# A change to a kernel

A Trainium2 kernel in Tile. Each change is traced through the code before it is run; then its result is given, and at the end why.

## The reference

~~~python
import math
import jax, jax.numpy as jnp
from jax import lax
import numpy as np
D_MODEL = 1024
BATCH = 1
SEQ = 2048
DEPTH = 1
MEM_LEN = 256
ATT_WIDTH = D_MODEL // 2
HEAD_DIM = 64
N_ATT_HEADS = ATT_WIDTH // HEAD_DIM
CONV_WIDTH = D_MODEL - ATT_WIDTH
CONV_K = 3
DILATED_PATTERNS = ((128, 1), (512, 4), (2048, 16))
N_MEM_HEADS = 4
MEM_HEAD_DIM = D_MODEL // N_MEM_HEADS
D_FF = 4 * D_MODEL
NORM_EPS = 1e-6
NEG_INF = -1e30
IN_COLS = 3 * ATT_WIDTH + 3 * CONV_WIDTH
kernel_name = "hybrid_dilated_attn_shortconv_block"
def rms_norm(x, g):
    xf = x.astype(jnp.float32)
    y = xf * lax.rsqrt(jnp.mean(xf * xf, axis=-1, keepdims=True) + NORM_EPS)
    return (y * g.astype(jnp.float32)).astype(x.dtype)
def dilated_window_attention(q, k, v, window, dilation):
    b, s, h, e = q.shape
    steps = window // dilation
    span = steps * dilation
    s_pad = -(-s // span) * span
    nb = s_pad // span
    pad = ((0, 0), (0, s_pad - s), (0, 0), (0, 0))
    def blocks(t):
        return jnp.pad(t, pad).reshape(b, nb, steps, dilation, h, e)
    def with_prev(t):
        prev = jnp.pad(t, ((0, 0), (1, 0), (0, 0), (0, 0), (0, 0), (0, 0)))[:, :-1]
        return jnp.concatenate([prev, t], axis=2)
    qb = blocks(q)
    kk = with_prev(blocks(k))
    vv = with_prev(blocks(v))
    scale = 1.0 / math.sqrt(e)
    scores = jnp.einsum('bnqrhe,bnkrhe->bnrhqk', qb, kk).astype(jnp.float32) * scale
    i = jnp.arange(steps)[:, None]
    j = jnp.arange(2 * steps)[None, :]
    band = (j >= i) & (j <= i + steps)
    has_prev = (jnp.arange(nb) > 0)[:, None, None]
    valid = band[None] & (has_prev | (j[None] >= steps))
    scores = jnp.where(valid[None, :, None, None], scores, NEG_INF)
    lse = jax.nn.logsumexp(scores, axis=-1)
    p = jnp.exp(scores - lse[..., None]).astype(v.dtype)
    o = jnp.einsum('bnrhqk,bnkrhe->bnqrhe', p, vv)
    o = o.reshape(b, s_pad, h, e)[:, :s]
    lse = jnp.transpose(lse, (0, 1, 4, 2, 3)).reshape(b, s_pad, h)[:, :s]
    return o, lse
def short_gated_conv(bg, cg, xc, conv_w):
    u = cg * xc
    up = jnp.pad(u, ((0, 0), (CONV_K - 1, 0), (0, 0)))
    s = u.shape[1]
    conv = sum(up[:, tap:tap + s] * conv_w[tap] for tap in range(CONV_K))
    return bg * conv
def hybrid_mixer(h, w_in, conv_w, g_attn_out, g_conv_out, w_out):
    b, s, _ = h.shape
    proj = h @ w_in
    q, k, v, bg, cg, xc = jnp.split(proj, 6, axis=-1)
    q = q.reshape(b, s, N_ATT_HEADS, HEAD_DIM)
    k = k.reshape(b, s, N_ATT_HEADS, HEAD_DIM)
    v = v.reshape(b, s, N_ATT_HEADS, HEAD_DIM)
    outs, lses = [], []
    for window, dilation in DILATED_PATTERNS:
        o, lse = dilated_window_attention(q, k, v, window, dilation)
        outs.append(o)
        lses.append(lse)
    mix_w = jax.nn.softmax(jnp.stack(lses, axis=0), axis=0)
    attn = jnp.einsum('pbsh,pbshe->bshe', mix_w, jnp.stack(outs, axis=0).astype(jnp.float32))
    attn = attn.astype(h.dtype).reshape(b, s, ATT_WIDTH)
    conv = short_gated_conv(bg, cg, xc, conv_w)
    merged = jnp.concatenate([rms_norm(attn, g_attn_out), rms_norm(conv, g_conv_out)], axis=-1)
    return merged @ w_out
def memory_cross_attention(h, mem_n, w_q_mem, w_kv_mem, w_o_mem):
    b, s, _ = h.shape
    q = (h @ w_q_mem).reshape(b, s, N_MEM_HEADS, MEM_HEAD_DIM)
    kv = mem_n @ w_kv_mem
    k, v = jnp.split(kv, 2, axis=-1)
    k = k.reshape(b, MEM_LEN, N_MEM_HEADS, MEM_HEAD_DIM)
    v = v.reshape(b, MEM_LEN, N_MEM_HEADS, MEM_HEAD_DIM)
    scores = jnp.einsum('bshe,bmhe->bhsm', q, k).astype(jnp.float32) / math.sqrt(MEM_HEAD_DIM)
    p = jax.nn.softmax(scores, axis=-1).astype(v.dtype)
    o = jnp.einsum('bhsm,bmhe->bshe', p, v).reshape(b, s, D_MODEL)
    return o @ w_o_mem
def squared_relu_mlp(h, w_up, w_down):
    a = jax.nn.relu(h @ w_up)
    return (a * a) @ w_down
def setup_inputs(seed: int = 0) -> dict:
    key = jax.random.key(seed)
    ks = jax.random.split(key, 17)
    f32 = jnp.float32
    def dense(k, fan_in, shape, gain=1.0):
        return jax.random.normal(k, shape, f32) * (gain * fan_in ** -0.5)
    def gain(k, n):
        return 1.0 + 0.02 * jax.random.normal(k, (n,), f32)
    return {
        "x": jax.random.normal(ks[0], (BATCH, SEQ, D_MODEL), f32),
        "mem": jax.random.normal(ks[1], (BATCH, MEM_LEN, D_MODEL), f32),
        "g_mix": gain(ks[2], D_MODEL),
        "w_in": dense(ks[3], D_MODEL, (D_MODEL, IN_COLS)),
        "conv_w": dense(ks[4], CONV_K, (CONV_K, CONV_WIDTH)),
        "g_attn_out": gain(ks[5], ATT_WIDTH),
        "g_conv_out": gain(ks[6], CONV_WIDTH),
        "w_out": dense(ks[7], D_MODEL, (D_MODEL, D_MODEL), 0.5),
        "g_xattn": gain(ks[8], D_MODEL),
        "g_mem": gain(ks[9], D_MODEL),
        "w_q_mem": dense(ks[10], D_MODEL, (D_MODEL, D_MODEL)),
        "w_kv_mem": dense(ks[11], D_MODEL, (D_MODEL, 2 * D_MODEL)),
        "w_o_mem": dense(ks[12], D_MODEL, (D_MODEL, D_MODEL), 0.5),
        "g_mlp": gain(ks[13], D_MODEL),
        "w_up": dense(ks[14], D_MODEL, (D_MODEL, D_FF)),
        "w_down": dense(ks[15], D_FF, (D_FF, D_MODEL), 0.5),
        "g_final": gain(ks[16], D_MODEL),
    }
def reference(x, mem, g_mix, w_in, conv_w, g_attn_out, g_conv_out, w_out,
              g_xattn, g_mem, w_q_mem, w_kv_mem, w_o_mem,
              g_mlp, w_up, w_down, g_final):
    for _ in range(DEPTH):
        x = x + hybrid_mixer(rms_norm(x, g_mix), w_in, conv_w, g_attn_out, g_conv_out, w_out)
        x = x + memory_cross_attention(rms_norm(x, g_xattn), rms_norm(mem, g_mem),
                                       w_q_mem, w_kv_mem, w_o_mem)
        x = x + squared_relu_mlp(rms_norm(x, g_mlp), w_up, w_down)
    return rms_norm(x, g_final)
_drawn_inputs = setup_inputs
def setup_inputs(seed=0):
    import zlib
    import numpy as np
    out = dict(_drawn_inputs(seed))
    spreads = {}
    factors = {'g_mix': 3.424,
     'g_attn_out': 8.0,
     'g_conv_out': 8.0,
     'g_xattn': 8.0,
     'g_mem': 8.0,
     'g_mlp': 4.941,
     'g_final': 2.866}
    for name, (base, spread) in spreads.items():
        noise = np.random.default_rng([zlib.crc32(name.encode()), seed]).standard_normal(out[name].shape)
        drawn = base * np.exp(spread * noise) if base else spread * noise
        out[name] = __import__('jax').numpy.asarray(drawn.astype(out[name].dtype))
    for name, factor in factors.items():
        out[name] = (out[name] * factor).astype(out[name].dtype)
    return out
~~~

## The kernel

This version passes the check below. Parts that the changes do not touch are left out, as marked.

~~~python
import concourse.bass as bass
from concourse import mybir
F32 = mybir.dt.float32
F32R = mybir.dt.float32r
AF = mybir.ActivationFunctionType
OP = mybir.AluOpType
AX = mybir.AxisListType
PSUM = bass.MemoryType.PSUM
T, D, FF, J = 2048, 1024, 4096, 256
KC = D // 128
NTB = T // 512
HT = 1024
EPS = 1e-6
NEG = -1e30
NPAGE, NW, NS = 20, 6, 10
def f(ap):
    return ap.bitcast(F32)
class Later:
    def __init__(self):
        self.t, self.n, self.todo = 0, 0, []
    def at(self, d, fn, *args):
        self.todo.append((self.t + d, self.n, fn, args))
        self.n += 1
    def tick(self):
        self.t += 1
        due = sorted(x for x in self.todo if x[0] <= self.t)
        self.todo = [x for x in self.todo if x[0] > self.t]
        for _, _, fn, args in due:
            fn(*args)
    def flush(self):
        while self.todo:
            self.tick()
def body(tc, a, out):
    with tc.manual_schedule():
        _body(tc, a, out)
def _body(tc, a, out):
    nc = tc.nc
    pe, dve, act, pool, sp = nc.tensor, nc.vector, nc.scalar, nc.gpsimd, nc.sync
    cp = tc.alloc_tile_pool(name="const", bufs=1)
    dp = tc.alloc_tile_pool(name="dram", bufs=1, space=bass.MemoryType.DRAM)
    mp = tc.alloc_tile_pool(name="main", bufs=1)
    pp = tc.alloc_tile_pool(name="psum", bufs=1, space=PSUM)
    lt = Later()
    later, tick = lt.at, lt.tick
    def page(shape, dt=F32):
        return mp.tile(shape, dt, name="pg", tag="pg", bufs=NPAGE)
    def w4(shape, dt=F32):
        return mp.tile(shape, dt, name="w4", tag="w4", bufs=NW)
    def s2(shape, dt=F32):
        return mp.tile(shape, dt, name="s2", tag="s2", bufs=NS)
    def bank(shape=(128, 512)):
        return pp.tile(list(shape), F32, name="ps", tag="ps", bufs=8)
    def const(name, shape):
        t = cp.tile(shape, F32, name=name)
        sp.dma_start(t, a[name])
        return t
    vd = dp.tile([3, T, 512], F32, name="vd")
    qkd = dp.tile([4, 4, 128, T], F32, name="qkd")
    bgd = dp.tile([NTB, 128, 4, 512], F32, name="bgd")
    ud = dp.tile([2, 128, 4, 512], F32, name="ud")
    cvd = dp.tile([4, 128, T], F32, name="cvd")
    atd = dp.tile([4, 128, T], F32, name="atd")
    x1d = dp.tile([KC, 128, T], F32, name="x1d")
    aqd = dp.tile([2, 2, 128, 4, 512], F32, name="aqd")
    wbd = dp.tile([2, 2, 128, 4, 512], F32, name="wbd")
    ptd = dp.tile([2, 2, 2, 128, 4, 512], F32, name="ptd")
    x2d = dp.tile([KC, 128, T], F32, name="x2d")
    memd = dp.tile([128, KC, J], F32, name="memd")
    mzd = dp.tile([4, 2, 3, 2, T], F32, name="mzd")
    btd = dp.tile([4, 3, 2, T], F32, name="btd")
    def split(hi, lo, src, eng=None):
        act.activation(hi, src, AF.Copy)
        (eng or dve).tensor_tensor(lo, src, f(hi), OP.subtract)
    def mm3(ps, items):
        n = len(items)
        for i, (wh, wl, xh, xl) in enumerate(items):
            pe.matmul(ps, wh, xh, start=i == 0, stop=False)
            pe.matmul(ps, wh, xl, start=False, stop=False)
            pe.matmul(ps, wl, xh, start=False, stop=i == n - 1)
    def rsqrt(dst, src, n, width):
        tmp = cp.tile([128, 32], F32, name="tmp", bufs=2)
        ms, s, r, t = (tmp[:, i * n:(i + 1) * n] for i in range(4))
        dve.tensor_scalar(ms, src, 1.0 / width, EPS, OP.mult, OP.add)
        act.activation(s, ms, AF.Sqrt)
        dve.reciprocal(r, s)
        dve.tensor_tensor(t, r, r, OP.mult)
        dve.tensor_tensor(t, t, ms, OP.mult)
        dve.tensor_scalar(t, t, -0.5, 1.5, OP.mult, OP.add)
        dve.tensor_tensor(dst, r, t, OP.mult)
    def rows(acc, to=None):
        n = acc.shape[1] // 128
        if to is None:
            to = cp.tile([128, 4], F32, name="rsum", bufs=3)[:, :n]
        tp = bank()[:, :n * 128]
        for j in range(n):
            pe.transpose(tp[:, j * 128:j * 128 + 128], acc[:, j * 128:j * 128 + 128], ident)
        dve.tensor_reduce(to, tp.rearrange("p (j c) -> p j c", c=128), op=OP.add, axis=AX.X)
        return to
    def rows_pe(acc):
        st = bank()
        n = acc.shape[1] // 128
        for j in range(n):
            pe.matmul(st[:, j:j + 1], acc[:, j * 128:j * 128 + 128], ones, start=True, stop=True)
        return st[:, :n]
    def bcast(r):
        rb = bank()
        n = r.shape[1]
        for j in range(n):
            pe.transpose(rb[:, j * 128:j * 128 + 128], r[:, j:j + 1].to_broadcast([128, 128]), ident)
        return rb[:, :n * 128]
    def rvec():
        return cp.tile([128, 8], F32, name="rvec", bufs=4)
    def addsq(acc, c, eng=None):
        if acc is None:
            acc = s2([128, c.shape[1]])
            act.activation(acc, c, AF.Square)
            return acc
        sq = s2([128, c.shape[1]])
        act.activation(sq, c, AF.Square)
        (eng or pool).tensor_tensor(acc, acc, sq, OP.add)
        return acc
    class Weights:
        def __init__(self, srcs, deep):
            self.srcs, self.deep, self.raw, self.hl = srcs, deep, {}, {}
        def load(self, i):
            if i >= len(self.srcs) or i in self.raw:
                return
            i -= i % 2
            t = page([128, 2, KC, 128])
            for j in range(2):
                self.raw[i + j] = t[:, j]
                sp.dma_start(t[:, j], self.srcs[i + j].rearrange("p (k c) -> p k c", k=KC))
        def split(self, i):
            if i < len(self.srcs) and i not in self.hl:
                self.load(i)
                self.hl[i] = w4([128, KC, 128], F32R), w4([128, KC, 128], F32R)
                for j, e in enumerate((dve if i else pool, pool)):
                    split(*(t_[:, 4 * j:4 * j + 4] for t_ in (*self.hl[i], self.raw[i])), e)
        def get(self, i):
            for d in range(2 + self.deep):
                self.split(i + d)
            for d in range(2, 7):
                self.load(i + d)
            return self.hl[i]
    order = (1, 2, 6, 7, 4, 5, 3)
    QUAD = [(0, 0), (0, 1), (1, 0), (1, 1)]
    DST = {1: (0, 0), 2: (0, 0), 6: (0, 1), 7: (1, 1), 4: (1, 0), 5: (1, 1), 3: (0, 1)}
    DONE = (2, 4, 5, 3)
    KIND = dict(enumerate(["vg", "ux", "qk"] * 2 + [None] * 2 + ["w", "w", "s", "s", "o", "o"] + ["up", "down"] * 8, -2))
    NS_ = len(KIND) - 2
    KEEP = {g: kd in ("ux", "qk", "up") or g == 1 for g, kd in KIND.items()}
    BQ = {g: {} for g in KIND}
    WQ, WP, OP_, S2_, TS, C = {}, {}, {}, {}, {}, {}
    LOOK = 4
    WHOLE = {(g, p) for g in range(-2, 12) if KIND[g] and (g == -2) for p in ((4, 5) if g == -2 else (2, 4))}
    bk, pss, OUT = {}, {}, {}
    WSUM = ({3: (-2, -1, 4, 5), 2: (-2, -1, 4, 5), 1: (14, 15, 16, 17), 4: (18, 19, 20, 21)},
            {3: (-2, -1, 2, 4), 2: (-2, 0, 3, 5), 1: (10, 13, 14, 17), 4: (18, 19, 20, 21)})
    OSUM = ({3: (0, 1, 2, 3), 2: (0, 1, 2, 3), 4: (6, 7, 8, 9), 1: (10, 11, 12, 13)},
            {3: (7, 7, 8, 8), 4: (11, 11, 12, 12), 1: (15, 15, 16, 16)})
    def w_load(g, i, j):
        WQ[g, i, j] = t_ = page([128, 4, 512])
        kd = KIND[g]
        if kd == "s":
            for m in range(4):
                t0 = g % 2 * HT + i * 512 + m * 128
                sp.dma_start(t_[:, m].rearrange("p (k c) -> p k c", k=4),
                             x1d[4 * j:4 * j + 4, :, t0:t0 + 128].rearrange("k p c -> p k c"))
        elif kd == "o":
            sp.dma_start(t_, wbd[i, j])
        else:
            src, r = {"vg": ("w_in", 0), "ux": ("w_in", 8), "qk": ("w_in", 16), "w": ("w_out", 0)}.get(kd, ("w_" + kd, (g - 12) // 2 % 4 * 8))
            if kd == "w":
                j = 1 - j
            sp.dma_start(t_, a[src][r + 4 * i:r + 4 * i + 4, :, j * 512:j * 512 + 512].rearrange("m p c -> p m c"))
    def w_src(g, p, m):
        return S2_[m] if p in (6, 3) else WQ[g, *{1: (0, 0), 2: (0, 1), 7: (0, 0), 4: (1, 1), 5: (1, 0)}[p]][:, m]
    def w_hi(n):
        g, r = divmod(n, 28)
        p, m = order[r // 4], r % 4
        if (g, p) in WHOLE:
            return
        src = w_src(g, p, m)
        if KIND[g] == "vg" and m > 1:
            WP[n] = t_ = page([128, 2, 4, 256], F32R) if m == 2 else WP[n - 1]
            hi, lo = (t_[:, l, :, m % 2 * 128:m % 2 * 128 + 128] for l in range(2))
            src = src.rearrange("p (k c) -> p k c", k=4)
        else:
            WP[n] = t_ = w4([128, 2, 4, 128], F32R)
            hi, lo = (t_[:, l].rearrange("p k c -> p (k c)") for l in range(2))
        act.activation(hi, src, AF.Copy)
        WP["lo", n] = lo, src, hi
    def w_lo(n, eng):
        if (n // 28, order[n % 28 // 4]) in WHOLE:
            return
        lo, src, hi = WP.pop(("lo", n))
        eng.tensor_tensor(lo, src, f(hi), OP.subtract)
    def w_sum(g, i, m):
        a11, a12, a21, a22 = (WQ[g, i_, j][:, m] for i_, j in QUAD)
        eng = pool if g == 6 and m > 1 else dve
        if i == 3:
            eng.tensor_tensor(a11, a11, a21, OP.subtract)
        if i == 2:
            S2_[m] = s2([128, 512])
            eng.tensor_tensor(S2_[m], a22, a11, OP.subtract)
        if i == 1:
            dve.tensor_tensor(a21, a21, a22, OP.add)
        if i == 4:
            dve.tensor_tensor(S2_[m], a12, S2_[m], OP.subtract)
    def o_sum(g, i, k):
        b11, b12, b21, b22 = (BQ[g][q][:, k] for q in QUAD)
        if g == -2:
            x, kx, y, op, to = {3: (b22, 4, b12, OP.subtract, b12), 2: (b11, 0, b12, OP.add, b11),
                                4: (b21, 4, b11, OP.subtract, b21), 1: (b22, 4, b11, OP.subtract, b11)}[i]
            dve.scalar_tensor_tensor(to, x, g_mix[:, kx + k:kx + k + 1], y, op0=OP.mult, op1=op)
            return
        if KEEP[g]:
            x, y, op = {3: (b12, b11, OP.subtract), 4: (b21, b12, OP.subtract), 1: (b22, b12, OP.subtract)}[i]
            to = TS[g, i, k] = s2([128, 512])
        else:
            x, y, op, to = {3: (b22, b12, OP.subtract, b12), 2: (b11, b12, OP.add, b11),
                            4: (b21, b11, OP.subtract, b21), 1: (b22, b11, OP.subtract, b11)}[i]
        dve.tensor_tensor(to, x, y, op)
    def o_src(g, p, k):
        if KEEP[g] and p in (7, 4, 5):
            return TS[g, {7: 3, 4: 4, 5: 1}[p], k]
        q = ({1: (0, 0), 2: (1, 0), 6: (0, 1), 3: (1, 1)} if KEEP[g] else
             {1: (0, 0), 2: (1, 0), 6: (0, 0), 7: (0, 1), 4: (1, 0), 5: (0, 0), 3: (1, 1)})[p]
        return BQ[g][q][:, k]
    def o_hi(o, k):
        g, r = divmod(o, 7)
        p = order[r]
        if (g, p) in WHOLE:
            return
        if k == 0:
            OP_[o] = [page([128, 4, 512], F32R) for l in range(2)]
        src = o_src(g, p, k)
        hi, lo = (OP_[o][l][:, k] for l in range(2))
        gk = {1: k, 2: 4 + k, 3: 4 + k}.get(p) if g == -2 else None
        if gk is None:
            act.activation(hi, src, AF.Copy)
        else:
            act.activation(hi, src, AF.Copy, scale=g_mix[:, gk:gk + 1])
        OP_["lo", o, k] = lo, src, hi, gk
    def o_lo(o, k, eng):
        if (o // 7, order[o % 7]) in WHOLE:
            return
        lo, src, hi, gk = OP_.pop(("lo", o, k))
        if gk is None:
            eng.tensor_tensor(lo, src, f(hi), OP.subtract)
        else:
            eng.scalar_tensor_tensor(lo, src, g_mix[:, gk:gk + 1], f(hi), op0=OP.mult, op1=OP.subtract)
    plan, post = {}, {}
    def put(n, *job):
        plan.setdefault(n, []).append(job)
    def after(n, *job):
        post.setdefault(n, []).append(job)
    def w_eng(n):
        g = n // 28
        if g == -2:
            return dve if n in (V0 + 13, V0 + 15, V0 + 17) else pool
        return dve if n % 4 == 1 and (KIND[g] in ("ux", "up", "down") and g != 19 or g == 10) else pool
    steps = [n for n in range(-56, NS_ * 28) if KIND[n // 28]]
    W0, V0 = 6 * 28, -56
    def w_at(n):
        if W0 <= n < W0 + 4:
            return W0 + (-2, -1, 0, 0)[n - W0], W0 + (-1, 0, 0, 1)[n - W0]
        if V0 + 8 <= n < V0 + 12:
            return (V0 + 7 + (n - V0 - 8) // 2,) * 2
        return n - LOOK, n - LOOK + 1
    def o_at(n, k):
        if n == V0:
            return n - 4, n - 4
        if n == V0 + 8:
            return (V0 + 6 + k // 2,) * 2
        return n - 4 + k // 2, n - 3 + k // 2
    for n in steps:
        put(w_at(n)[0], w_hi, n)
        if n % 4 == 0:
            for k in range(4):
                put(o_at(n, k)[0], o_hi, n // 4, k)
    put(V0 + 4, lambda: x_half())
    for n in steps:
        put(w_at(n)[1], w_lo, n, w_eng(n))
        if n % 4 == 0:
            for k in range(4):
                put(o_at(n, k)[1], o_lo, n // 4, k, dve)
    for g in KIND:
        if KIND[g]:
            for fn, tab in ((w_sum, WSUM[KEEP[g]]), (o_sum, OSUM[KEEP[g]])):
                for i, ds in tab.items():
                    for m, d in enumerate(ds):
                        if g == 6 and i in (2, 3):
                            d = (1, 2, 4, 5)[m] if fn is w_sum else (3, 3, 4, 4)[m]
                        if g == -2 and i in (2, 3):
                            d = (6 if fn is w_sum else 5) + m // 2
                        if g == -2 and fn is o_sum and i == 4:
                            d = 8 + m
                        put(28 * g + d, fn, g, i, m)
        if KIND[g] and g + 1 < NS_ and KIND[g + 1]:
            for d, q in ((13, (0, 0)), (19, (1, 1)), (21, (1, 0)), (22, (0, 1))):
                after(28 * g + d, w_load, g + 1, *q)
    def ahead(n):
        for fn, *args in plan.pop(n, ()):
            fn(*args)
    def behind(n):
        for fn, *args in post.pop(n, ()):
            fn(*args)
    def done(n):
        g, r = divmod(n, 28)
        OUT[KIND[g]](g, order[r // 4], r % 4, pss.pop(n))
    def step(n, prev=True):
        if prev:
            done(n - 1)
        ahead(n)
        pss[n] = mlp_mm(n)
        behind(n)
        tick()
    def mlp_mm(n, cols=slice(0, 512), mid=None):
        r = n % 28
        p, m = order[r // 4], r % 4
        if cols.start == 0:
            if p in (1, 2, 5):
                bk[p, m] = bank()
        ps = bk[{6: 1, 7: 1, 4: 1, 3: 5}.get(p, p), m][:, cols]
        if (n // 28, p) in WHOLE:
            return whole_mm(n, p, m, ps)
        wt, o = WP[n], OP_[n // 4]
        if KIND[n // 28] == "vg" and m > 1:
            for t in range(2):
                ts = slice((2 * m - 4 + t) * 128, (2 * m - 3 + t) * 128)
                for k in range(4):
                    for j, (l, x) in enumerate(((0, 0), (0, 1), (1, 0))):
                        pe.matmul(ps[:, t * 256:t * 256 + 256], o[x][:, k, ts], wt[:, l, k],
                                  start=t == k == j == 0 and p in (1, 2, 5), stop=k == 3 and j == 2, skip_group_check=True)
            return ps
        for k in range(4):
            for j, (l, x) in enumerate(((0, 0), (0, 1), (1, 0))):
                pe.matmul(ps, wt[:, l, k], o[x][:, k, cols], start=k == 0 and j == 0 and p in (1, 2, 5),
                          stop=k == 3 and j == 2, skip_group_check=True)
            if mid and k == 1:
                mid()
        return ps
    def whole_mm(n, p, m, ps):
        g = n // 28
        for t in range(2 if KIND[g] == "vg" and m > 1 else 1):
            for k in range(4):
                x, to = o_src(g, p, k), ps
                w = w_src(g, p, m)[:, k * 128:k * 128 + 128]
                if KIND[g] == "vg" and m > 1:
                    b = 2 * m - 4 + t
                    qi = {2: (0, 1), 4: (1, 1), 5: (1, 0)}[p]
                    w, x = x[:, b * 128:b * 128 + 128], WQ[g, *qi][:, 2:4, k * 128:k * 128 + 128]
                    to = ps[:, t * 256:t * 256 + 256].rearrange("p (j c) -> p j c", j=2)
                pe.matmul(to, w, x, start=t == k == 0 and p in (1, 2, 5), stop=k == 3, skip_group_check=True)
        return ps
    def half(hf, j):
        return slice(hf * HT + j * 512, hf * HT + j * 512 + 512)
    acc_ = {}
    def square(key, y, eng):
        sq = s2([128, 512])
        act.activation(sq, y, AF.Square)
        if key not in acc_:
            acc_[key] = sq
        else:
            later(1, eng.tensor_tensor, acc_[key], acc_[key], sq, OP.add)
    def dma(dst, src):
        sp.dma_start(dst, src)
    XH = [{}, {}]
    BQ.update({-1: XH[0], 0: XH[0], 1: XH[1], 2: XH[1], 3: XH[1]})
    XR, rx, rbx = BQ[-2], {}, {}
    def h_load(to, hf, i, j):
        to[i, j] = page([128, 4, 512])
        sp.dma_start(to[i, j], a["xT"][:, 4 * i:4 * i + 4, half(hf, j)])
    WQ[-2, 0, 0] = page([128, 4, 512])
    XR[0, 0] = page([128, 4, 512])
    g_mix = cp.tile([128, KC], F32, name="g_mix")
    sp.dma_start(WQ[-2, 0, 0][:, 0], a["w_in"][0, :, :512])
    for k in range(4):
        sp.dma_start(XR[0, 0][:, k], a["xT"][:, k, :512])
        if k == 0:
            sp.dma_start(g_mix, a["g_mix"])
    for m in range(1, 4):
        sp.dma_start(WQ[-2, 0, 0][:, m], a["w_in"][m, :, :512])
    ones = cp.tile([128, 1], F32, name="ones")
    dve.memset(ones, 1.0)
    dummy = cp.tile([128, 1], F32, name="dummy")
    act.activation(dummy, ones, AF.Sqrt)
    WQ[-2, 0, 1] = page([128, 4, 512])
    sp.dma_start(WQ[-2, 0, 1][:, 0], a["w_in"][0, :, 512:])
    h_load(XR, 0, 1, 0)
    for m in range(1, 4):
        sp.dma_start(WQ[-2, 0, 1][:, m], a["w_in"][m, :, 512:])
    h_load(XR, 0, 0, 1)
    h_load(XR, 0, 1, 1)
    w_load(-2, 1, 0)
    WQ[-2, 1, 1] = page([128, 4, 512])
    for m in range(4):
        sp.dma_start(WQ[-2, 1, 1][:, m], a["w_in"][4 + m, :, 512:])
    ident = const("ident", [128, 128])
    g_ac = const("g_ac", [128, KC])
    g_x = const("g_xattn", [128, KC])
    g_mem = const("g_mem", [128, KC])
    g_mlp = const("g_mlp", [128, KC])
    g_fin = const("g_final", [128, KC])
    cw = const("conv_w", [128, 4, 3])
    r1 = cp.tile([128, 16], F32, name="r1")
    r1s = cp.tile([128, 16], F32, name="r1s")
    ss2 = cp.tile([128, 16], F32, name="ss2")
    rc = cp.tile([128, 16], F32, name="rc")
    X01 = XR[0, 1]
    def x_half():
        XR[0, 1] = page([128, 4, 512])
        for k in range(4):
            act.activation(XR[0, 1][:, k], X01[:, k], AF.Copy, scale=g_mix[:, k:k + 1])
    def h_sq(hf, i, j, k):
        x = XH[1][i, j] if hf else X01 if (i, j) == (0, 1) else XR[i, j]
        square(("x", hf, j), x[:, k], pool)
    def h_rows(hf, j):
        st = rows(acc_["x", hf, j])
        rx[hf, j] = rvec()
        rsqrt(rx[hf, j][:, :4], st, 4, D)
    def h_rb(hf, j):
        rbx[hf, j] = s2([128, 512])
        act.activation(rbx[hf, j], bcast(rx[hf, j][:, :4]), AF.Copy)
    def h_scale(hf, i, j, k):
        x = XH[hf][i, j][:, k]
        dve.scalar_tensor_tensor(x, x, g_mix[:, 4 * i + k:4 * i + k + 1], rbx[hf, j], op0=OP.mult, op1=OP.mult)
    def h_sum(hf, k):
        b11, b12, b21, b22 = (XH[hf][q][:, k] for q in QUAD)
        dve.tensor_tensor(b12, b22, b12, OP.subtract)
        dve.tensor_tensor(b12, b11, b12, OP.add)
    def store_v(b, i, vs):
        a_, rr = divmod(b, 4)
        cs = slice(i * 256, i * 256 + 256)
        sp.dma_start(vd[2, b * 128:b * 128 + 128, cs], vs)
        sp.dma_start(vd[1].rearrange("(n rr a u) c -> rr a n u c", n=4, rr=4, a=4)[rr, a_][:, :, cs], vs)
        sp.dma_start(vd[0].rearrange("(n r u) c -> r n u c", n=16, r=16)[b][:, :, cs], vs)
    def vg_out(g, p, m, ps):
        i, j = DST[p]
        if (g, i, j) not in C:
            C[g, i, j] = page([128, 4, 512])
        c = C[g, i, j][:, m]
        if p in (1, 6, 7, 4):
            act.activation(c, ps, AF.Copy)
        else:
            dve.tensor_tensor(c, ps, c, OP.add)
        if p in DONE:
            later(9 if g < 0 and p == 2 else 1, vg_done, g, i, j, m)
    def vg_done(g, i, j, m):
        hf = (g + 2) // 3
        c = C[g, i, j]
        if m < 2:
            if hf == 0:
                dve.tensor_tensor(c[:, m], c[:, m], rbx[0, j], OP.mult)
            if m == 1:
                later(1, dma, bgd[2 * hf + j, :, 2 * i:2 * i + 2], c[:, 0:2])
            return
        for t in range(2):
            b = 2 * m - 4 + t
            vs = c[:, m, t * 256:t * 256 + 256]
            if hf == 0:
                act.activation(vs, vs, AF.Copy, scale=rx[0, j][:, b:b + 1])
            later(1, store_v, hf * 8 + j * 4 + b, i, vs)
    for i, j, ds in ((0, 0, (2, 2, 3, 3)), (1, 0, (6, 6, 7, 7)), (1, 1, (8, 8, 9, 9)), (0, 1, (10, 10, 11, 11))):
        for k in range(4):
            after(V0 + ds[k], h_sq, 0, i, j, k)
    for d, fn, j in ((10, h_rows, 0), (11, h_rb, 0), (13, h_rows, 1), (14, h_rb, 1)):
        after(V0 + d, fn, 0, j)
    for hf, n, q in ((0, V0, {(0, 0): 12, (1, 0): 16, (1, 1): 19, (0, 1): 21}),
                     (1, 0, {(0, 0): 5, (1, 0): 7, (1, 1): 15, (0, 1): 17})):
        for (i, j), d in q.items():
            after(n + d, h_load, XH[hf], hf, i, j)
        for i, j, ds in ((0, 0, (17, 18, 19, 20)), (1, 0, (21, 22, 23, 24)), (1, 1, (26, 26, 27, 27)), (0, 1, (28, 28, 29, 30))):
            for k in range(4):
                after(n + ds[k], h_scale, hf, i, j, k)
        for k in range(4):
            after(n + 29 + k, h_sum, hf, k)
    for i, j, d in ((0, 0, 8), (1, 0, 10), (1, 1, 18), (0, 1, 20)):
        for k in range(4):
            after(d + k // 2, h_sq, 1, i, j, k)
    for d, fn, j in ((15, h_rows, 0), (16, h_rb, 0), (24, h_rows, 1), (25, h_rb, 1)):
        after(d, fn, 1, j)
    U, BG, CY = {}, {}, {}
    def ux_out(g, p, m, ps):
        hf = (g + 1) // 3
        i, j = DST[p]
        if i == 0 or j:
            if (g, i, j) not in C:
                C[g, i, j] = page([128, 4, 512])
            c = C[g, i, j][:, m]
        if p in (1, 6, 7):
            act.activation(c, ps, AF.Copy)
        elif p == 4:
            c = C[g, 0, 0][:, m]
# ... lines 496 to 504 left out
    def qk_split(g, i, j, m, src):
        if m % 2 == 0:
            bk["k"] = page([128, 2, 2, 512], F32R)
        t_ = bk["k"][:, m % 2]
        act.activation(t_[:, 0], src, AF.Copy)
        later(1, dve.tensor_tensor, t_[:, 1], src, f(t_[:, 0]), OP.subtract)
        for l in range(2):
            later(1 + l, dma, qkd[m, 2 * i + l, :, half(g // 3, j)], f(t_[:, l]))
    def qk_out(g, p, m, ps):
        i, j = DST[p]
        if p == 4:
            qk_split(g, i, j, m, ps)
            return
        if (g, i, j) not in C:
            C[g, i, j] = page([128, 4, 512])
        c = C[g, i, j][:, m]
# ... lines 521 to 526 left out
    def u_load(j):
        U[0, j] = page([128, 4, 512])
        sp.dma_start(U[0, j], ud[j])
    def bg_load(hf, j):
        BG[hf, j] = page([128, 4, 512])
        sp.dma_start(BG[hf, j], bgd[2 * hf + j])
    def u_edge():
        U["e"] = [None] * 4
        for c in range(4):
            if c % 2 == 0:
                t_ = s2([128, 2, 2, 128])
                dve.memset(t_[:, :, :, 0:1], 0.0)
            dve.tensor_copy(t_[:, c % 2, :, 1:128], U[1, 1][:, c].rearrange("p (r u) -> p r u", u=128)[:, 2:4, 0:127])
            U["e"][c] = t_[:, c % 2].rearrange("p r u -> p (r u)")
# ... lines 541 to 545 left out
        before = U[(tb - 1) // 2, (tb - 1) % 2][:, c] if tb else U["e"][c]
# ... lines 547 to 554 left out
    def conv_tap(y, u, before, w):
        n = before.shape[1]
        dve.scalar_tensor_tensor(y[:, n:], u[:, :512 - n], w, y[:, n:], op0=OP.mult, op1=OP.add)
        dve.scalar_tensor_tensor(y[:, :n], before, w, y[:, :n], op0=OP.mult, op1=OP.add)
    def conv_rows(tb):
        rsqrt(rc[:, tb * 4:tb * 4 + 4], rows(acc_["c", tb]), 4, 512)
    for n, fn, *args in ((57, u_load, 0), (57, u_load, 1), (58, bg_load, 0, 1), (80, bg_load, 1, 0), (95, bg_load, 1, 1),
                         (111, u_edge), (106, u_load, 0), (108, bg_load, 0, 0)):
        after(n, fn, *args)
    for (hf, j), ds in {(0, 1): (60, 63, 66, 70), (1, 0): (85, 88, 91, 94), (1, 1): (103, 105, 107, 109),
                        (0, 0): (117, 118, 119, 121)}.items():
# ... lines 566 to 568 left out
    def mem_load(src):
        mem["x"] = page([128, KC, J])
        sp.dma_start(mem["x"], src)
    def mk(k):
        return mem["x"][:, k]
    def mem_sum(k):
        mem["acc"] = addsq(mem.get("acc"), mk(k), dve)
    def mem_rows():
        st = rows(mem["acc"])
        mem["r"] = rvec()
        rsqrt(mem["r"][:, :2], st, 2, D)
    def mem_scale(k):
        if k == 0:
            mem["rb"] = bcast(mem["r"][:, :2])
        dve.scalar_tensor_tensor(mk(k), mk(k), g_mem[:, k:k + 1], mem["rb"], op0=OP.mult, op1=OP.mult)
        if k == 7:
            later(2, dma, memd, mem["x"])
    def mem_pages():
        mem["hl"] = [page([128, KC, J], F32R) for l in range(2)]
    def mem_split(k):
        split(mem["hl"][0][:, k], mem["hl"][1][:, k], mk(k), pool)
    WS2 = Weights([a["w_kv"][i] for i in range(8)] + [a["w_qT"][i] for i in range(8)], True)
    for n, fn, *args in ((32, mem_load, a["memT"]), (40, mem_rows), (94, mem_load, memd), (98, mem_pages),
                         (98, WS2.load, 0), (106, WS2.load, 2), (109, WS2.load, 4), (108, WS2.split, 0), (109, WS2.split, 1)):
        after(n, fn, *args)
    for k in range(KC):
        after(34 + k // 2, mem_sum, k)
# ... lines 596 to 602 left out
    K, QT, VT = {}, {}, {}
    def load_q(pr):
        for h in range(2):
            QT[pr, 2, h] = t_ = page([128, T], F32R)
            for l in range(2):
                sp.dma_start(f(t_[l * 64:l * 64 + 64]), qkd[pr, l, h * 64:h * 64 + 64])
# ... lines 609 to 623 left out
    def load_k(pr, h, i):
        K[pr, h, i] = t_ = page([128, T], F32R)
        src = qkd[pr, 2 + i, h * 64:h * 64 + 64]
        sp.dma_start(f(t_[0:64]), src)
        if pr:
            sp.dma_start(f(t_[64:128]), src)
    def dup_k(h, i):
        dve.tensor_copy(K[0, h, i][64:128], f(K[0, h, i][0:64]))
    def load_v(pr, pat):
        VT[pr, pat] = t_ = page([128, 16, 128])
        sp.dma_start(t_, vd[pat].rearrange("(b q) c -> q b c", q=128)[:, :, pr * 128:pr * 128 + 128])
# ... lines 635 to 639 left out
    QO = (0, 2, 4, 6, 8, 9, 11, 13)
    def halves(t_, pat):
        if pat == 1:
            return t_.rearrange("p (a h u) -> p h a u", a=4, h=2)
        return t_.rearrange("p (r h u) -> p h r u", r=16, h=2)
    def first(pat, b):
        return pat == 2 or (pat == 1 and b < 4) or (pat == 0 and b == 0)
    def qk(i):
        pr, pat, b = units[i]
        if pat == 2 and b == 0:
            stat[pr] = cp.tile([128, 2, 96], F32, name="stat", bufs=2)
# ... lines 651 to 658 left out
        kj = {(1, 10): 0, (1, 13): 1, (0, 1): 2, (0, 4): 3}.get((pat, b))
        if kj is not None and pr < 3:
            load_k(pr + 1, kj // 2, kj % 2)
        S = bank()
        Sm = s2([128, 512])
        P = s2([128, 512])
# ... lines 665 to 705 left out
    def kblocks(i):
        pr, pat, b = units[i]
        if first(pat, b):
            return [(0, b)]
        return [(0, b - 4 if pat == 1 else b - 1), (1, b)]
    def tr(i):
        kbs = kblocks(i)
        pt = bank()
        t_ = s2([128, 2, 2, 128])
        for j, (half, _) in enumerate(kbs):
            for h in range(2):
                pe.transpose(pt[:, j * 256 + h * 128:j * 256 + h * 128 + 128],
                             PR[i][:, h * 256 + half * 128:h * 256 + half * 128 + 128], ident)
        w = 256 * len(kbs)
        dve.tensor_copy(t_.rearrange("p i h q -> p (i h q)")[:, :w], pt[:, :w])
        PTT[i] = t_
    def pv(i):
# ... lines 723 to 729 left out
        V = VT[pr, pat]
# ... lines 731 to 746 left out
    def comb_t(pr):
        cb["s"] = ts_ = w4([128, 2, 128])
        for i in range(2):
            tp = bank()[:96, :128]
            pe.transpose(tp, stat[pr][:, i], ident)
            dve.tensor_copy(ts_[:96, i], tp)
    def comb_st(pr):
        ts_ = cb["s"]
        for i in range(2):
            d = mzd[pr, i]
            for h in range(2):
                sp.dma_start(d[0, h].rearrange("(r b u) -> b r u", r=16, b=16), ts_[h * 16:h * 16 + 16, i])
                sp.dma_start(d[1, h].rearrange("(a b u) -> b a u", a=4, b=16), ts_[32 + h * 16:48 + h * 16, i])
            sp.dma_start(d[2].rearrange("h (b q) -> (h b) q", b=16), ts_[64:96, i])
    def comb_ld(pr):
        cb["w"] = w4([128, 14, 32])
        for i in range(2):
            sp.dma_start(cb["w"][:, i * 3:i * 3 + 3],
                         mzd[pr, i].rearrange("p h t -> p (h t)").rearrange("p (g c) -> g p c", c=32))
# ... lines 766 to 782 left out
    def comb_bt(pr):
        sp.dma_start(btd[pr].rearrange("p h t -> p (h t)").rearrange("p (g c) -> g p c", c=32), cb["w"][:, 6:9])
    def comb_tb(pr, tb, eng, bts):
        ts = slice(tb * 512, tb * 512 + 512)
        N = [NT[pr, i] for i in range(3)]
        n = 0
        for i in range(3):
            for x, y, op in ((N[i], bts[i], OP.mult), (N[0], N[i][:, ts], OP.add))[:2 if i else 1]:
                x = x[:, ts]
                if pr == 3:
                    later(n if tb else n // 2, eng.tensor_tensor, x, x, y, op)
                else:
                    eng.tensor_tensor(x, x, y, op)
                n += 1
    def comb_ldb(pr, tb, eng, d1, d2):
        ts = slice(tb * 512, tb * 512 + 512)
        b01 = w4([128, 2, 512])
        b2 = (s2 if pr == 3 else w4)([128, 512])
        bts = [b01[:, 0], b01[:, 1], b2]
        for h in range(2):
            hs = slice(h * 64, h * 64 + 64)
            sp.dma_start(b01[hs], btd[pr, 0:2, h, ts].unsqueeze(0).to_broadcast([64, 2, 512]))
            sp.dma_start(b2[hs], btd[pr, 2, h:h + 1, ts].to_broadcast([64, 512]))
        later(d1, comb_tb, pr, tb, eng, bts)
        if pr < 3 or tb > 1:
            later(d2, dma, atd[pr, :, ts], NT[pr, 0][:, ts])
    def combine(pr):
        last = pr == 3
        eng = dve if last else pool
        for d, fn in zip((1, 1, 4) if last else (1, 2, 4), (comb_t, comb_st, comb_ld)):
            later(d, fn, pr)
        for i in range(3):
            later((4, 5, 5)[i] if last else 8 + 2 * i, comb_w, pr, i, eng)
# ... lines 816 to 822 left out
    def y_load(i, tb):
        yb[i, tb] = d = {"y": page([128, 4, 512])}
        n = 4 if i or tb > 1 else 3
        ts = slice(tb * 512, tb * 512 + 512)
        sp.dma_start(d["y"][:, :n], (atd, cvd)[i][:n, :, ts].rearrange("k p t -> p k t"))
        d["k"] = [d["y"][:, k] for k in range(n)]
        if n == 3:
            d["k"].append(NT[3, 0][:, ts])
        if i:
            d["r"] = rc[:, tb * 4:tb * 4 + 4]
    def y_sum(i, tb):
        d = yb[i, tb]
        acc = None
        for k in range(4):
            acc = addsq(acc, d["k"][k], dve)
        d["acc"] = acc
    def y_rows(i, tb):
        d = yb[i, tb]
        st = rows_pe(d["acc"])
        d["r"] = rvec()[:, :4]
        rsqrt(d["r"], st, 4, 512)
    def y_rb(i, tb):
        d = yb[i, tb]
        d["rb"] = bcast(d["r"])
    def y_k(i, tb, k):
        d = yb[i, tb]
        dve.scalar_tensor_tensor(d["y"][:, k], d["k"][k], g_ac[:, 4 * i + k:4 * i + k + 1], d["rb"],
                                 op0=OP.mult, op1=OP.mult)
    def y_scale(i, tb, t0, step=0):
        later(t0, y_rb, i, tb)
        for k in range(4):
            later(t0 + step * k, y_k, i, tb, k)
    A = {}
# ... lines 856 to 882 left out
    def mem_proj(t, w, KV, eng):
        ps = bank()[:, :J]
        mm3(ps, [(w[0][:, k], w[1][:, k], mem["hl"][0][:, k], mem["hl"][1][:, k]) for k in range(KC)])
        split(KV[0][:, t], KV[1][:, t], ps, eng)
# ... lines 887 to 905 left out
    WS = Weights([a["w_kv"][i] for i in range(8, 16)] + [a["w_o"][i] for i in range(8)], True)
    for i in range(len(units) + 4):
        if i % 2 == 0:
            for fn, d in ((qk, 0), (tr, 2), (pv, 4)):
                for u in (i - d, i - d + 1):
                    if (2 if fn is qk else 0) <= u < len(units):
                        fn(u)
                        if fn is pv and units[u][1:] == (0, 15):
                            combine(units[u][0])
        if i == 192 - 40:
# ... lines 916 to 929 left out
    R = {}
    def r_load(g, i, j):
        R[g, i, j] = page([128, 4, 512])
        ts = half(g % 2, j)
        sp.dma_start(R[g, i, j], a["xT"][:, 4 * i:4 * i + 4, ts] if g < 8 else
                     x1d[4 * i:4 * i + 4, :, ts].rearrange("k p t -> p k t"))
    def x1_rows(tb, acc):
        st = rows_pe(acc)
        rsqrt(r1[:, tb * 4:tb * 4 + 4], st, 4, D)
        dve.tensor_scalar(r1s[:, tb * 4:tb * 4 + 4], r1[:, tb * 4:tb * 4 + 4], -1.0 / 16, None, OP.mult)
        dve.tensor_scalar(r1[:, tb * 4:tb * 4 + 4], r1[:, tb * 4:tb * 4 + 4], 1.0 / 16, None, OP.mult)
    def x2_rows(tb, acc):
        rows(acc, ss2[:, tb * 4:tb * 4 + 4])
    def res_out(g, p, m, ps):
        t = g % 2
        i, j = DST[p]
        y = R[g, i, j][:, m]
        dve.tensor_tensor(y, ps, y, OP.add)
        if p in DONE:
            square((g, j), y, pool)
            if m == 3:
                later(1, dma, (x1d if g < 8 else x2d)[4 * i:4 * i + 4, :, half(t, j)].rearrange("k p t -> p k t"), R[g, i, j])
            if (p, m) in ((4, 3), (3, 3)):
                later(3, x1_rows if g < 8 else x2_rows, 2 * t + j, acc_[g, j])
    PT = {}
    def b_load(g, i, j):
        BQ[g][i, j] = page([128, 4, 512])
        sp.dma_start(BQ[g][i, j], aqd[i, j] if g < 10 else ptd[g - 10, i, j])
    def soft_out(g, p, m, ps):
        i, j = DST[p]
        if (g, i, j) not in C:
            C[g, i, j] = page([128, 4, 512])
        P = C[g, i, j][:, m]
# ... lines 963 to 966 left out
        sm = cp.tile([128, 8], F32, name="small", bufs=6)
# ... lines 968 to 979 left out
    def soft_norm(P2, sm):
        dve.reciprocal(sm[:, 6:8], sm[:, 4:6])
        for h in range(2):
            dve.tensor_scalar(P2[:, h], P2[:, h], sm[:, 6 + h:7 + h], None, OP.mult)
    def soft_t(g, i, j, m, P):
        pt = bank((128, 4, 128))
        for k in range(4):
            pe.transpose(pt[:, k], P[:, k * 128:k * 128 + 128], ident)
        if m == 0:
            PT[g, j, i] = page([128, 4, 512])
        act.activation(PT[g, j, i][:, :, m * 128:m * 128 + 128], pt, AF.Copy)
        if m == 3:
            later(1, dma, ptd[g - 8, j, i], PT[g, j, i])
    X, Y = [{}, {}], {}
    ssr = {}
    FIN = 14
    def x_load(hf, i, j):
        X[hf][i, j] = page([128, 4, 512])
        sp.dma_start(X[hf][i, j], x2d[4 * i:4 * i + 4, :, half(hf, j)].rearrange("k p t -> p k t"))
    def x_rs(hf):
        ssr[hf] = rvec()
        rsqrt(ssr[hf], ss2[:, hf * 8:hf * 8 + 8], 8, D)
    def x_rb(hf, j):
        ssr["rb", hf, j] = bcast(ssr[hf][:, j * 4:j * 4 + 4])
    def x_scale(hf, j, k):
        x = X[hf][k // 4, j][:, k % 4]
        dve.scalar_tensor_tensor(x, x, g_mlp[:, k:k + 1], ssr["rb", hf, j], op0=OP.mult, op1=OP.mult)
    def x_sum(hf, k):
        b11, b12, b21, b22 = (X[hf][i, j][:, k] for i, j in QUAD)
        dve.tensor_tensor(b12, b22, b12, OP.subtract)
        dve.tensor_tensor(b12, b11, b12, OP.add)
    def y_in(hf, i, j):
        Y[hf, i, j] = page([128, 4, 512])
        sp.dma_start(Y[hf, i, j], x2d[4 * i:4 * i + 4, :, half(hf, j)].rearrange("k p t -> p k t"))
    def up_out(g, p, m, ps):
        i, j = DST[p]
        if (g, i, j) not in C:
            BQ[g + 1][i, j] = C[g, i, j] = page([128, 4, 512])
        c = C[g, i, j][:, m]
# ... lines 1019 to 1027 left out
    def fin_rows(hf, j):
        st = rows(acc_["y", hf, j])
        ssr["f", hf, j] = rvec()
        rsqrt(ssr["f", hf, j][:, :4], st, 4, D)
    def fin_rb(hf, j):
        ssr["fb", hf, j] = bcast(ssr["f", hf, j][:, :4])
    def fin_m(hf, j, k):
        y = Y[hf, k // 4, j][:, k % 4]
        dve.scalar_tensor_tensor(y, y, g_fin[:, k:k + 1], ssr["fb", hf, j], op0=OP.mult, op1=OP.mult)
        if k % 4 == 3:
            sp.dma_start(out[k - 3:k + 1, :, half(hf, j)].rearrange("k p t -> p k t"), Y[hf, k // 4, j])
    def final(hf, j):
        later(1, fin_rows, hf, j)
        d = 2 if hf else FIN
        later(d, fin_rb, hf, j)
        for k in range(KC):
            later(d + 1 + (k // 2 if hf else k), fin_m, hf, j, k)
    def down_out(g, p, m, ps):
        q, hf = (g - 12) // 2 % 4, (g - 12) // 8
        i, j = DST[p]
        y = Y[hf, i, j][:, m]
        dve.tensor_tensor(y, ps, y, OP.add)
        if q == 3 and p in DONE:
            square(("y", hf, j), y, dve if hf and j and p == 3 else pool)
            if (p, m) in ((4, 3), (3, 3)):
                later(1, final, hf, j)
            if hf == 1 and j == 1:
                act.activation(y, y, AF.Copy, scale=g_fin[:, 4 * i + m:4 * i + m + 1])
# ... lines 1056 to 1059 left out
    def y_put(i, tb):
        BQ[6 + tb // 2][1 - i, tb % 2] = yb[i, tb]["y"]
# ... lines 1062 to 1074 left out
    XLD = {(0, 0): 4, (1, 0): 6, (1, 1): 12, (0, 1): 13}
    XSC = {(0, 0): (9, 11, 13, 15), (1, 0): (20, 21, 22, 23), (1, 1): (21, 22, 23, 24), (0, 1): (27, 28, 29, 30)}
# ... lines 1077 to 1093 left out
    B = {}
# ... lines 1095 to 1153 left out
    def last_mm(h, mid=None):
        cs = slice(h * 256, h * 256 + 256)
        y = Y[1, 0, 1][:, 3, cs]
        dve.tensor_tensor(y, mlp_mm(n, cs, mid), y, OP.add)
        act.activation(sq[h], y, AF.Square)
    def last_rows(h):
        st = bk["st"]
        for j in range(2):
            c = 2 * h + j
            pe.matmul(st[:, c:c + 1], acc_["y", 1, 1][:, c * 128:c * 128 + 128], ones, start=True, stop=False)
            pe.matmul(st[:, c:c + 1], sq[h][:, j * 128:j * 128 + 128], ones, start=False, stop=True)
        rsqrt(rv[h][:, :2], st[:, 2 * h:2 * h + 2], 2, D)
    def last_rb(h):
        rbp[h] = bcast(rv[h][:, :2])
        act.activation(rbs[h], rbp[h], AF.Copy)
    def last_out(h, *work):
        cs = slice(h * 256, h * 256 + 256)
        hs = slice(HT + 512 + h * 256, HT + 768 + h * 256)
        for (i, j), eng in work:
            for m in (2 * j, 2 * j + 1):
                y = Y[1, i, 1][:, m, cs]
                if (i, m) == (0, 3):
                    dve.scalar_tensor_tensor(y, y, g_fin[:, 3:4], rbp[h], op0=OP.mult, op1=OP.mult)
                else:
                    eng.tensor_tensor(y, y, rbs[h] if eng is pool else rbp[h], OP.mult)
            k = 4 * i + 2 * j
            sp.dma_start(out[k:k + 2, :, hs].rearrange("k p t -> p k t"), Y[1, i, 1][:, 2 * j:2 * j + 2, cs])
# ... lines 1181 to 1199 left out
    def feat(m):
        return np.ascontiguousarray(m.reshape(-1, 128, m.shape[1]).transpose(1, 0, 2))
    def mtiles(w):
        k, m = w.shape
        return np.ascontiguousarray(w.reshape(k // 128, 128, m // 128, 128).transpose(2, 1, 0, 3)
                                    .reshape(m // 128, 128, k))
    def col(g):
        return np.ascontiguousarray(g.reshape(-1, 128).T)
# ... lines 1208 to 1223 left out
    def mask(qi, ki, kb, cur):
        ok = ((kb == cur - 1) & (ki >= qi)) | ((kb == cur) & (ki <= qi))
        return np.where(ok, np.float32(0), np.float32(NEG)).astype(np.float32)
# ... lines 1227 to 1239 left out
def kernel(**inputs):
# ... lines 1241 to 1246 left out
    aps = {n: nc.dram_tensor(n, v.shape, mybir.dt.from_np(v.dtype), kind="ExternalInput").ap()
           for n, v in arrays.items()}
    out = nc.dram_tensor("out_0_dram", (KC, 128, T), F32, kind="ExternalOutput").ap()
# ... lines 1250 to 1257 left out
~~~

## The check

Each version is built for the chip and then run in the instruction-level simulator with its race detector on. The run must end, and the outputs must be finite and agree with the reference within bounds. A version can fail by a data race, a semaphore race, a deadlock, NaN or inf, wrong values, a read of memory that it has not written, or a refusal by the build. The simulator fills memory that was never written with NaN and refuses most reads of bytes that still belong to an earlier tile. Tile gives a tile its slot at its first write; tiles of one tag take their slots in the order in which the code first writes them, while other ready work may be reordered; a deadlock over slots is found when the kernel is built.

## Change 1, to the kernel above

~~~diff
--- before.py
+++ after.py
@@ -152,7 +152,7 @@
     BQ = {g: {} for g in KIND}
     WQ, WP, OP_, S2_, TS, C = {}, {}, {}, {}, {}, {}
     LOOK = 4
-    WHOLE = {(g, p) for g in range(-2, 12) if KIND[g] and (g == -2) for p in ((4, 5) if g == -2 else (2, 4))}
+    WHOLE = {(g, p) for g in range(-2, 12) if KIND[g] and (g in (10,11)) for p in ((4, 5) if g == -2 else (2, 4))}
     bk, pss, OUT = {}, {}, {}
     WSUM = ({3: (-2, -1, 4, 5), 2: (-2, -1, 4, 5), 1: (14, 15, 16, 17), 4: (18, 19, 20, 21)},
             {3: (-2, -1, 2, 4), 2: (-2, 0, 3, 5), 1: (10, 13, 14, 17), 4: (18, 19, 20, 21)})
~~~

### Trace

1. The diff has one hunk, the filter in `WHOLE`. With `KIND` counted from -2, the groups are -2 "vg", 6 and 7 "w", 8 and 9 "s", 10 and 11 "o". Before, the set was {(-2,4), (-2,5)}. After, it is {(10,2), (10,4), (11,2), (11,4)}. It touches `w_hi`, `w_lo`, `o_hi`, `o_lo` and `mlp_mm`, hence the `pg` and `w4` tags, the `BQ` and `WQ` pages and the products' banks.

2. Group -2: do products 4 and 5 now get operands in time? Product 4 starts at relative step 16. `o_hi` runs at 12 and 13 on b21, which `o_sum` i=4 finishes at `d = 8 + m`, steps 8 to 11. Product 5 starts at 20. Its `o_hi` runs at 16, 16, 17, 17, while `o_sum` i=1 runs at 15, 15, 16, 16, so each chunk is ready one step earlier. `gk` is None for both products, which is right because the sums already apply `g_mix`. For the weights, a21 is summed at 14 to 17 and split at 16 to 19, and a22 is never altered. The values hold.

3. Does the group -2 addition exhaust the 20 `pg` slots? Products 4 and 5 each add two operand pages, plus one packed weight page from `KIND[g] == "vg" and m > 1`.
   - Step 14: 3 weight pages (01, 10, 11), 3 XR, 4 operand, 2 packed, 3 C, 1 XH, 1 next weight, which is 17.
   - Step 19: 2 + 1 + 4 + 2, up to 4 C, 3 XH, 2 next weights, which is at most 18.
   - Step 22: 0 + 1 + 4 + 2 + 3 + 4 + 4 = 18.
   The printed allocations stay under 20. In `w4`, products 4 and 5 add two tiles each, for m = 0 and 1. The four-step look-ahead keeps at most two products' tiles alive, four of six. No slot cycle shows.

4. Groups 10 and 11: are the direct operands legal and laid out correctly? `whole_mm` takes `w_src(g, p, m)[:, k * 128:k * 128 + 128]`, a [128,128] fp32 stationary slice, and `o_src`, a [128,512] moving slice. That is one 2 KiB bank of output, within the limit the Trainium skill's PSUM page states. Both operands are fp32 in SBUF. The split path views the same row as "p (k c)", so k maps the same way. `start` is set at k = 0 for product 2, which takes its own bank, and product 4 adds to product 1's bank. This closes with no flag fault.

5. The split path copies its source early; the whole path reads it at its own step. Is a source altered between? Product 2 is `order[1]`, relative steps 4 to 7. `KEEP[10]` is False, since "o" is not listed and g is not 1. `o_src(10, 2, k)` is therefore `BQ[10][1, 0][:, k]`, b21. The first dictionary of `OSUM` has `4: (6, 7, 8, 9)`, and neither the `g == 6` nor the `g == -2` override applies. At that entry `o_sum` writes `(b21, b11, OP.subtract, b21)` in place.

6. By hand for g = 10, base 280:
   - Steps 284 and 285 (m = 0, 1) read all four chunks of the original b21.
   - At 286, `step` calls `ahead(n)` before `mlp_mm(n)`. `o_sum(10, 4, 0)` has already turned chunk 0 into b21 - b11, and m = 2 reads that chunk.
   - At 287, chunk 1 has gone too, and m = 3 reads chunks 0 and 1 altered.
   Formerly `o_hi` copied b21 at 280 and 281, and `o_lo` finished by 282. Group 11, base 308, repeats it at 314 and 315.

7. Does this become a race? Both accesses are to a tracked tile in program order, so Tile makes the matmul wait for the subtraction. The result is a consistent read of the wrong value: finite and written.

8. Product 4 in groups 10 and 11 runs at steps 16 to 19. b21 is final after step 9. a22 is `WQ[g, 1, 1]`, which `w_sum` i=1 only reads. The next group's load goes to a new page after step 19. Product 4's operand is sound, and dropping the split pages relieves `pg`.

9. Is the error large? For m = 2 one of four contraction chunks of A12·B21 uses b21 - b11, where b11 already carries the sum from i=2; for m = 3, two chunks do. Product 2 adds into output quadrant (0,0) through `res_out`, which feeds x2, the MLP and the final norm. This is a full-size change to part of the memory attention output, not rounding. `g_mem` at 8 makes that contribution substantial. `soft_out` is partly left out, but it cannot restore b21 between those steps.

10. Ranking: the in-place update of b21 ahead of product 2's late read is certain on every schedule. Deadlock in group -2 is only a residual risk, since the printed page count peaks near 18. The forecast is finite wrong values.

Verdict before the run: it gives wrong values (chance of passing: 3 in 100).

### Result

The version gave wrong values.

~~~text
output 0 (1, 2048, 1024): relative error 1.993e-01 (under 2e-2 is asked for); farthest at (0, 432, 494): 0.699526846408844 for 5.408583164215088
~~~

## Trying a fix

Steps 5 and 6 found it. The relative error 1.993e-01 on output 0 fits product 2 reading b21 after `o_sum` i=4 altered it. Of the direct reads, only this one needs a later sum. For groups 10 and 11, the existing 8 + m override supplies it.

~~~diff
--- before.py
+++ after.py
@@ -295,5 +295,5 @@
                         if g == -2 and i in (2, 3):
                             d = (6 if fn is w_sum else 5) + m // 2
-                        if g == -2 and fn is o_sum and i == 4:
+                        if g in (-2, 10, 11) and fn is o_sum and i == 4:
                             d = 8 + m
                         put(28 * g + d, fn, g, i, m)
~~~

Product 2 reads b21 at relative steps 4 to 7, and its sums now start at 8. Chunk k is subtracted at 8 + k, before `o_sum` i=1 changes b11 at 10 + k, and is final by 11, before product 4 reads at 16. No tile is added. The remaining risk is a second wrong value behind the left-out lines or in the newly split group -2, whose printed order holds. Chance of passing: 93 in 100.

The patched version passed the check.

The pass confirms that the later sums close the fault and that group -2, split again, holds; the patched version was not run on a chip. The patch cures: products 2 and 4 of groups 10 and 11 stay whole, and the sums move two steps later with no tile added. Setting the shared `OSUM` entry to (8, 9, 10, 11) would give groups 10 and 11 the same steps, but would also move groups that do not need it; that was not run.

## Why change 1 failed

A split copy fixes an operand's value when it is taken; a direct read takes whatever the tile holds at the product's own step. Before the change, `o_hi` and `o_lo` had copied the operand before the in-place sum, so the same `OSUM` line did no harm. Program order holds, so the failing version would compute the same wrong sums on a chip (not run).

The trace in hindsight. The forecast was right; steps 5 and 6 decided it, and their step numbers 284 to 287, 314 and 315 recount correctly. Step 2 is false where it says "`o_sum` i=1 runs at 15, 15, 16, 16" and "each chunk is ready one step earlier". `KEEP[-2]` is False and neither group -2 override covers i=1, so the sums run at 10, 11, 12, 13; against `o_hi` at 16, 16, 17, 17 the lead is 6, 5, 5, 4 steps. Its conclusion survives: the patched version passed with group -2 split. Step 10's doubt about a deadlock is settled too, since the failing version ran to the end. Step 3's page count leans on printed allocations only.

To carry over. When an operand's early split copy is replaced by a direct read at the product's own step, list every in-place update of that source. An update that came before the copy must come before the first direct read; one that came after the copy must come after the last direct read, and still before the next reader that needs its result.
